# A change to a kernel

A Trainium2 kernel in raw Bass. Each change is traced through the code before it is run; then its result is given, and at the end why.

## The inputs

From the reference program:

~~~python
D_MODEL = 1024
BATCH = 1
SEQ = 256
DEPTH = 2
DEC_BATCH = 8
DEC_SEQ = 1
PAST_LEN = 1024
PAGE_SIZE = 128
N_A_LAYERS = DEPTH // 2
N_B_LAYERS = DEPTH - N_A_LAYERS
CHUNK = 128
D_SGU = 2 * D_MODEL
SGU_GROUPS = 8
SGU_GROUP_DIM = D_SGU // SGU_GROUPS
N_HEADS = 16
QK_NOPE_DIM = 128
QK_ROPE_DIM = 64
V_HEAD_DIM = 128
Q_LORA_RANK = 384
KV_LORA_RANK = 256
ROPE_THETA = 10000.0
D_FF = -(-8 * D_MODEL // (3 * 256)) * 256
ATTN_SCALE = (QK_NOPE_DIM + QK_ROPE_DIM) ** -0.5
EPS = 1e-6
Q_BLOCK = 128
kernel_name = "yoco_chunk_sgu_mla_decoder_step"
_drawn_inputs = setup_inputs
def setup_inputs(seed: int = 0) -> dict:
    key = jax.random.key(seed)
    ks = jax.random.split(key, 26)
    f32 = jnp.float32
    def w(k, shape, fan_in):
        return jax.random.normal(k, shape, f32) * fan_in ** -0.5
    def gain(k, shape):
        return 1.0 + 0.05 * jax.random.normal(k, shape, f32)
    n_pages = PAST_LEN // PAGE_SIZE
    n_used = DEC_BATCH * n_pages
    n_phys = n_used + max(1, n_used // 4)
    perm = jax.random.permutation(ks[3], n_phys)[:n_used]
    page_table = perm.reshape(DEC_BATCH, n_pages).astype(jnp.int32)
    return {
        "x_prompt": jax.random.normal(ks[0], (BATCH, SEQ, D_MODEL), f32),
        "x_sample": jax.random.normal(ks[1], (DEC_BATCH, DEC_SEQ, D_MODEL), f32),
        "cache_kv_latent": jax.random.normal(ks[2], (n_phys, PAGE_SIZE, KV_LORA_RANK), f32),
        "cache_k_rope": jax.random.normal(ks[4], (n_phys, PAGE_SIZE, QK_ROPE_DIM), f32),
        "page_table": page_table,
        "norm_mix": gain(ks[5], (DEPTH, D_MODEL)),
        "sgu_w_in": w(ks[6], (N_A_LAYERS, D_MODEL, 2 * D_SGU), D_MODEL),
        "sgu_v_norm": gain(ks[7], (N_A_LAYERS, D_SGU)),
        "sgu_w_s": 0.5 * w(ks[8], (N_A_LAYERS, SGU_GROUPS, CHUNK, CHUNK), CHUNK),
        "sgu_b_s": 1.0 + 0.1 * jax.random.normal(ks[9], (N_A_LAYERS, SGU_GROUPS, CHUNK), f32),
        "sgu_w_out": w(ks[10], (N_A_LAYERS, D_SGU, D_MODEL), D_SGU),
        "norm_ffn": gain(ks[11], (DEPTH, D_MODEL)),
        "ffn_w_in": w(ks[12], (DEPTH, D_MODEL, 2 * D_FF), D_MODEL),
        "ffn_w_out": w(ks[13], (DEPTH, D_FF, D_MODEL), D_FF),
        "kv_norm": gain(ks[14], (D_MODEL,)),
        "w_dkv": w(ks[15], (D_MODEL, KV_LORA_RANK + QK_ROPE_DIM), D_MODEL),
        "kv_latent_norm": gain(ks[16], (KV_LORA_RANK,)),
        "w_uk": w(ks[17], (KV_LORA_RANK, N_HEADS, QK_NOPE_DIM), KV_LORA_RANK),
        "w_uv": w(ks[18], (KV_LORA_RANK, N_HEADS, V_HEAD_DIM), KV_LORA_RANK),
        "w_dq": w(ks[19], (N_B_LAYERS, D_MODEL, Q_LORA_RANK), D_MODEL),
        "q_norm": gain(ks[20], (N_B_LAYERS, Q_LORA_RANK)),
        "w_uq": w(ks[21], (N_B_LAYERS, Q_LORA_RANK, N_HEADS * (QK_NOPE_DIM + QK_ROPE_DIM)), Q_LORA_RANK),
        "w_o": w(ks[22], (N_B_LAYERS, N_HEADS * V_HEAD_DIM, D_MODEL), N_HEADS * V_HEAD_DIM),
        "final_norm": gain(ks[23], (D_MODEL,)),
    }
def setup_inputs(seed=0):
    import zlib
    import numpy as np
    out = dict(_drawn_inputs(seed))
    spreads = {}
    factors = {'q_norm': 8.0}
    for name, (base, spread) in spreads.items():
        noise = np.random.default_rng([zlib.crc32(name.encode()), seed]).standard_normal(out[name].shape)
        drawn = base * np.exp(spread * noise) if base else spread * noise
        out[name] = __import__('jax').numpy.asarray(drawn.astype(out[name].dtype))
    for name, factor in factors.items():
        out[name] = (out[name] * factor).astype(out[name].dtype)
    return out
~~~

## The kernel

This version passes the check below. Parts that the changes do not touch are left out, as marked.

~~~python
from contextlib import ExitStack
import numpy as np
import concourse.bass as bass
from concourse import mybir
F32 = mybir.dt.float32
F32R = mybir.dt.float32r
I32 = mybir.dt.int32
ACT = mybir.ActivationFunctionType
ALU = mybir.AluOpType
AX = mybir.AxisListType.X
P = 128
D = 1024
NP_, NS = 256, 8
T = NP_ + NS
# ... lines 15 to 17 left out
GROUPS = 8
FF = 2816
KF = FF // P
H = 16
PAIRS = H // 2
LAT, ROPE, NOPE = 256, 64, 128
KL = LAT // P
# ... lines 25 to 31 stand in the diff
PAST = 1024
THETA = 10000.0
BLK = 8
SLAB = BLK * P
RING = 4
AHEAD = 3
BANKS = 4
FO = 3
STAGES = {}
_s = _n = 0
for _name, _chunks, _slabs in (("v", KS, KS), ("u", KS, KS), ("so", KD, 2 * KD), ("fi0", 2 * KF, 2 * KF),
                               ("fo0", KD, FO * KD), ("dq", KQ, KQ), ("kv", 4, 4), ("hd", 8 * PAIRS, 2 * PAIRS),
# ... lines 44 to 48 left out
NORMS = [("mix0", D, KD), ("v", DS, KS), ("ffn0", D, KD), ("mix1", D, KD), ("q", QR, KQ), ("lat", LAT, KL),
# ... lines 50 to 53 left out
STEPS = 5
def wait(eng, sem, c, i=0, k=0):
    if isinstance(i, int):
        if c + k * i > 0:
# ... lines 58 to 64 stand in the diff
            return c.enter_context(nc.sbuf_tensor(name, shape, dt))
        def sem(name):
            return ctx.enter_context(nc.semaphore(name))
        ps = ctx.enter_context(nc.psum_tensor("ps", [P, 8, 512], F32))
# ... lines 69 to 74 left out
        ident = sb("ident", [P, P])
        ones = sb("ones", [P, P])
        Ra = sb("Ra", [P, T])
        Rb = sb("Rb", [P, T])
        Rc = sb("Rc", [P, T])
        ms = sb("ms", [P, T])
        yr = sb("yr", [P, T])
        yy = sb("yy", [P, T])
        acc = sb("acc", [P, T])
        sq = sb("sq", [P, 2, T])
        tt = sb("tt", [P, 3, T])
# ... lines 86 to 88 left out
        gl = sb("gl", [P, KL, 1])
        gq = sb("gq", [P, KQ, 1])
        tab = sb("tab", [1, NS * PAGES], I32)
        G = {"mix0": 0, "mix1": 1, "ffn0": 2, "ffn1": 3, "kv": 4, "final": 5}
# ... lines 93 to 99 stand in the diff
            wshi = sb("wshi", [P, GROUPS, P], F32R, a)
            wslo = sb("wslo", [P, GROUPS, P], F32R, a)
            bsb = sb("bsb", [P, GROUPS, P], c=a)
            ws00 = sb("ws00", [P, GROUPS, 1], c=a)
            vn = sb("vn", [P, 2, NP_], c=a)
            vs = sb("vs", [P, KS, NS], c=a)
# ... lines 106 to 112 left out
        with ExitStack() as f:
# ... lines 114 to 116 left out
        uvhi = sb("uvhi", [P, H * KL, P], F32R)
        uvlo = sb("uvlo", [P, H * KL, P], F32R)
        cT = sb("cT", [P, KL, T])
        kr = sb("kr", [P, T])
# ... lines 121 to 130 stand in the diff
        rih = sb("rih", [P, 2, 2])
        ohi = sb("ohi", [P, H, T], F32R)
        olo = sb("olo", [P, H, T], F32R)
# ... lines 134 to 140 stand in the diff
            with ExitStack() as b1:
                uvraw = sb("uvraw", [P, H * KL, P], c=b1)
            with ExitStack() as b2:
                qnhi = sb("qnhi", [P, 2, T], F32R, b2)
                qnlo = sb("qnlo", [P, 2, T], F32R, b2)
                qrhi = sb("qrhi", [P, T], F32R, b2)
# ... lines 147 to 174 stand in the diff
        psum_read = sem("psum_read")
        sq_done, acc_done, sum_done, root_done, norm_step, rms_ready = map(
            sem, ("sq_done", "acc_done", "sum_done", "root_done", "norm_step", "rms_ready"))
        xhi_done, xlo_done = map(sem, ("xhi_done", "xlo_done"))
        gelu_done, wshi_done, wslo_done, vn_done, vs_done, vt_done, vthi_done, vtlo_done = map(
            sem, ("gelu_done", "wshi_done", "wslo_done", "vn_done", "vs_done", "vt_done", "vthi_done", "vtlo_done"))
        mix_done, mixr_done, mbs_done, gt_done, ghi_done, glo_done = map(
            sem, ("mix_done", "mixr_done", "mbs_done", "gt_done", "ghi_done", "glo_done"))
        silu_done, act_done, ahi_done, alo_done = map(sem, ("silu_done", "act_done", "ahi_done", "alo_done"))
        cqhi_done, cqlo_done, rope_step, kr_done, krz_done, krhi_done, krlo_done = map(
            sem, ("cqhi_done", "cqlo_done", "rope_step", "kr_done", "krz_done", "krhi_done", "krlo_done"))
        c_done, cthi_done, ctlo_done, cn_done, cnhi_done, cnlo_done, cns_done, rcs_done, uvhi_done, uvlo_done = map(
            sem, ("c_done", "cthi_done", "ctlo_done", "cn_done", "cnhi_done", "cnlo_done", "cns_done", "rcs_done",
                  "uvhi_done", "uvlo_done"))
        q_done, qnhi_done, qnlo_done, qr_done, qrhi_done, qrlo_done, qlhi_done, qs_done = map(
            sem, ("q_done", "qnhi_done", "qnlo_done", "qr_done", "qrhi_done", "qrlo_done", "qlhi_done", "qs_done"))
        sc_done, sm_done, max_done, nm_done, exp_done, ri_done, pn_done, pt_done, pthi_done, ptlo_done = map(
            sem, ("sc_done", "sm_done", "max_done", "nm_done", "exp_done", "ri_done", "pn_done", "pt_done",
# ... lines 193 to 211 stand in the diff
            sp.dma_start(h[:], xT.rearrange("(k p) t -> p k t", p=P)).then_inc(h_in, 16)
            sp.dma_start(gn[:].rearrange("p g k o -> p (g k o)"), gains).then_inc(gains_in, 16)
            def load(c, i=0, k=0):
                wait(sp, lo_ready, c - RING + 1, i, k)
                sp.dma_start(raw[:, c % RING, :], w_stream[i * k + c if k else c]).then_inc(raw_ready[c % RING], 16)
            for c in range(RING):
                load(c)
            sp.dma_start(tab[:], table).then_inc(tab_in, 16)
            first = (STAGES["wo"][0] + AHEAD + RING) // RING
            with sp.Fori(1, first) as i:
                for c in range(RING):
                    load(c, i, RING)
            done = first * RING
            for c in range(done, STAGES["wo"][0] + AHEAD + RING):
# ... lines 226 to 243 stand in the diff
            with sp.Fori(0, (SLABS - done) // RING) as i:
                for c in range(RING):
                    load(done + c, i, RING)
            for c in range(done + (SLABS - done) // RING * RING, SLABS):
                load(c)
            for m in range(0, KD, 2):
                sp.wait_ge(y_done, m + 2)
                sp.dma_start(y_out[:, m:m + 2, :], h[:, m:m + 2, :]).then_inc(y_saved, 16)
            sp.wait_ge(y_saved, 16 * KD // 2)
        @block.gpsimd
        def _(pool):
            pool.dma_start(gv[:].rearrange("p k o -> p (k o)"), v_gain).then_inc(sgu_in, 16)
# ... lines 256 to 260 left out
            pool.dma_start(gl[:].rearrange("p k o -> p (k o)"), lat_gain).then_inc(rope_in, 16)
            pool.dma_start(gq[:].rearrange("p k o -> p (k o)"), q_gain).then_inc(rope_in, 16)
            pool.memset(ones[:], 1.0).then_inc(const_done, 1)
            pool.memset(eps[:], EPS).then_inc(const_done, 1)
            pool.memset(ident[:], 0.0).then_inc(const_done, 1)
            pool.memset(mask[:], 0.0).then_inc(const_done, 1)
            pool.memset(masks[:], 0.0).then_inc(const_done, 1)
            pool.wait_ge(const_done, 5)
            pool.affine_select(out=ident[:], in_=ident[:], compare_op=ALU.not_equal, fill=1.0, base=0,
                               pattern=[[-1, P]], channel_multiplier=1).then_inc(const_done, 1)
            for at in (0, 2 * P):
                pool.affine_select(out=mask[:, at:at + P], in_=mask[:, at:at + P], compare_op=ALU.is_ge, fill=NEG,
# ... lines 273 to 279 stand in the diff
                               pattern=[[0, GROUPS], [1, P]], channel_multiplier=-1).then_inc(wsm_done, 1)
            pool.wait_ge(vs_done, KS)
            pool.dma_start(v_out, vs[:]).then_inc(v_saved, 16)
            wait(pool, slab_used, STAGES["dq"][0])
            pool.dma_start(uvraw[:], w_uv).then_inc(uv_in, 16)
            pool.wait_ge(c_done, KL)
# ... lines 286 to 291 stand in the diff
        def _(act):
            def split(c, i=0, k=0):
                if isinstance(i, int) and c + k * i >= SLABS:
# ... lines 295 to 297 left out
                act.activation(whi[:, c % RING, :], raw[:, c % RING, :], ACT.Copy).then_inc(hi_ready, 1)
            def square(q, m, src, i=0, k=0):
                wait(act, acc_done, ACC0[q] + m - 1, i, k)
                act.activation(sq[:, m % 2, :], src, ACT.Square).then_inc(sq_done, 1)
            def root(name):
# ... lines 303 to 305 left out
                act.activation(yr[:], ps[:, 4, 0:T], ACT.Sqrt, bias=eps[:, 0:1],
                               scale=1.0 / NORMS[q][1]).then_inc(root_done, 1)
            def prepare(name, m, i=0, k=0):
                at = i * k + m if k else m
# ... lines 310 to 312 left out
                act.activation(xhi[:, at, :], h[:, at, :], ACT.Copy,
                               scale=gn[:, G[name], at, :]).then_inc(xhi_done, 1)
                if name == "mix1":
                    act.activation(x2hi[:, at, :], h[:, at, :], ACT.Copy,
                                   scale=gn[:, G["kv"], at, :]).then_inc(xhi_done, 1)
# ... lines 318 to 420 left out
            def pair(p, i=0, k=0, q=True, back=True):
                hd = lambda e: 2 * p + e
                n = HD_N + 8 * p
                if back:
                    for e in range(2):
                        wait(act, nm_done, hd(e) - 1, i, 2 * k)
                        for part, (lo, hi_) in enumerate(((0, P), (P, 3 * P))):
                            act.activation(pr[:, e, lo:hi_], pr[:, e, lo:hi_], ACT.Exp, bias=nmh[:, e, part:part + 1],
                                           accum_out=rsh[:, e, part:part + 1]).then_inc(exp_done, 1)
# ... lines 430 to 456 left out
                if back:
                    for e in range(2):
                        wait(act, uv_done, hd(e) - 1, i, 2 * k)
                        act.activation(ohi[:, i * (2 * k) + (hd(e) - 2) if k else hd(e) - 2, 0:NP_], ps[:, 6 + e, 0:NP_],
                                       ACT.Copy).then_inc(ohi_done, 1)
            act.wait_ge(cn_done, 2)
            act.activation(cNhi[:].rearrange("p a b -> p (a b)"), ps[:, 6, :], ACT.Copy).then_inc(cnhi_done, 1)
            act.wait_ge(uv_in, 16)
            act.activation(uvhi[:], uvraw[:], ACT.Copy).then_inc(uvhi_done, 1)
            pair(0, back=False)
            pair(1)
            with act.Fori(0, PAIRS // 2 - 1) as i:
# ... lines 469 to 494 stand in the diff
            residual("wo", "ffn1", 2, 4, KD)
            ffn_in(1)
            residual("fo1", "final", FO, 4, KD)
            root("final")
        @block.vector
        def _(dve):
            def lo_of(out, full, hi):
                return dve.tensor_tensor(out, full, hi.bitcast(F32), ALU.subtract)
            def split(c, i=0, k=0):
                if isinstance(i, int) and c + k * i >= SLABS:
# ... lines 505 to 528 left out
            def prepare(name, m, i=0, k=0):
                at = i * k + m if k else m
# ... lines 531 to 612 left out
            def residual(stage, name, per, unroll):
                s0, n0 = STAGES[stage]
                def chunk(m, i, k):
                    at = i * k + m if k else m
# ... lines 617 to 661 left out
            for d in range(KQ):
                dve.wait_ge(slab_used, s0 + d + 1)
                scaled(tt[:, d, :], n0 + d, Ra)
# ... lines 665 to 667 left out
                dve.scalar_tensor_tensor(out=cqlo[:, d, :], in0=tt[:, d, :], scalar=gq[:, d, :],
                                         in1=cqhi[:, d, :].bitcast(F32), op0=ALU.mult,
                                         op1=ALU.subtract).then_inc(cqlo_done, 1)
            s0, n0 = STAGES["kv"]
            for e in range(2):
# ... lines 673 to 679 stand in the diff
                    scaled(cT[:, e, :], n0 + e, Ra)
                    split(s0 + e + AHEAD)
                    if e == 0:
                        inverse_root("q", Rb)
                    add_square(NQ["lat"], e)
                else:
                    scaled(tt[:, e - KL, :], n0 + e, Ra)
                    split(s0 + e + AHEAD)
            dve.wait_ge(psum_read, n0 + 4)
            dve.tensor_tensor(tt[:, 0, :], tt[:, 0, :], cosb[:], ALU.mult).then_inc(rope_step, 1)
            dve.tensor_tensor(tt[:, 1, :], tt[:, 1, :], sinb[:], ALU.mult).then_inc(rope_step, 1)
# ... lines 691 to 712 left out
            def pair(p, i=0, k=0, q=True, back=True):
                hd = lambda e: 2 * p + e
# ... lines 715 to 733 left out
                if q:
                    split(HD_S + 2 * p + AHEAD, i, 2 * k)
                    for e in range(2):
                        wait(dve, q_done, 6 * p + e + 1, i, 6 * k)
                        scaled(tt[:, e, :], n + e, Rb)
                    for e in range(2):
                        wait(dve, qnhi_done, hd(e) + 1, i, 2 * k)
                        lo_of(qnlo[:, e, :], tt[:, e, :], qnhi[:, e, :]).then_inc(qnlo_done, 1)
                    wait(dve, q_done, 6 * p + 3, i, 6 * k)
                    scaled(tt[:, 2, :], n + 2, ms)
                    wait(dve, q_done, 6 * p + 4, i, 6 * k)
                    scaled(sq[:, 0, :], n + 3, yy)
                    wait(dve, psum_read, n + 4, i, 8 * k)
                    dve.tensor_tensor(sq[:, 1, :], tt[:, 2, :], sq[:, 0, :], ALU.add).then_inc(qr_done, 1)
# ... lines 748 to 754 stand in the diff
                        wait(dve, pthi_done, hd(e) - 1, i, 2 * k)
                        lo_of(ptlo[:, e, :], ps[:, 6 + e, 0:3 * P], pthi[:, e, :]).then_inc(ptlo_done, 1)
                if q:
                    for e in range(2):
                        for c in range(KL):
                            bank = (n + 4 + 2 * e + c) % BANKS
                            wait(dve, qlhi_done, 4 * p + 2 * e + c + 1, i, 4 * k)
                            dve.tensor_copy(qsl[:, c, :, i * (2 * k) + hd(e) if k else hd(e)],
                                            ps[:, bank, NP_:T]).then_inc(qs_done, 1)
                            lo_of(qllo[:, e, c, :], ps[:, bank, 0:T], qlhi[:, e, c, :]).then_inc(psum_read, 1)
                if back:
                    for e in range(2):
                        wait(dve, olhi_done, hd(e) - 1, i, 2 * k)
                        lo_of(ollo[:, e].rearrange("p c k -> p (c k)"), ps[:, 6 + e, :],
# ... lines 769 to 771 left out
                if back:
                    for e in range(2):
                        wait(dve, ohi_done, hd(e) - 1, i, 2 * k)
                        at = i * (2 * k) + (hd(e) - 2) if k else hd(e) - 2
                        lo_of(olo[:, at, 0:NP_], ps[:, 6 + e, 0:NP_], ohi[:, at, 0:NP_]).then_inc(olo_done, 1)
            pair(0, back=False)
            pair(1)
            with dve.Fori(0, PAIRS // 2 - 1) as i:
# ... lines 780 to 829 stand in the diff
            residual("wo", "ffn1", 2, 4)
            ffn_in(1)
            residual("fo1", "final", FO, 4)
            inverse_root("final", Ra)
            for m in range(KD):
                dve.scalar_tensor_tensor(out=h[:, m, :], in0=h[:, m, :], scalar=gn[:, G["final"], m, :], in1=Ra[:],
                                         op0=ALU.mult, op1=ALU.mult).then_inc(y_done, 1)
        @block.tensor
        def _(pe):
# ... lines 839 to 842 left out
            def main(c, n, blocks, rhs, i=0, ks=0, kn=0, ready=None):
                wait(pe, psum_read, n - BANKS + 1, i, kn)
                out = ps[:, n % BANKS, 0:T]
                for b in range(blocks):
# ... lines 847 to 852 left out
                    last = passes(out, whi[:, s % RING, w], wlo[:, s % RING, w], *rhs(b), b == 0, b == blocks - 1)
# ... lines 854 to 871 left out
            def mix(u_, i):
                slot = u_ % 2
# ... lines 874 to 876 left out
                for a in range(2):
                    last = passes(ps[:, 7, a * P:a * P + P], vthi[:, slot, a, :], vtlo[:, slot, a, :],
                                  wshi[:, g, :], wslo[:, g, :], True, True)
                last.then_inc(mix_done, 1)
            def u_chunk(u_, i):
                first = isinstance(i, int) and u_ == 0
# ... lines 883 to 956 left out
            def scores(p, i=0, k=0):
                wait(pe, qrlo_done, p + 1, i, k)
                for e in range(2):
                    wait(pe, psum_read, HD_N + 8 * p + 6 + 2 * e, i, 8 * k)
                    wait(pe, sm_done, 2 * p + e - 1, i, 2 * k)
                    for lo, width, q0 in ((0, P, 0), (P, 2 * P, P)):
# ... lines 963 to 967 left out
                        last = passes(out, qrhi[:, qs], qrlo[:, qs], krzhi[:, e, 0:width], krzlo[:, e, 0:width],
                                      False, True)
                    last.then_inc(sc_done, 1)
            def turn(p, i=0, k=0):
                for e in range(2):
                    hd = 2 * p - 2 + e
                    wait(pe, pn_done, 2 * hd + 2, i, 4 * k)
                    wait(pe, olo_done, hd - 1, i, 2 * k)
                    for b in range(3):
                        last = pe.transpose(ps[:, 6 + e, b * P:b * P + P], pr[:, e, b * P:b * P + P], ident[:])
                    last.then_inc(pt_done, 1)
            def attend(p, i=0, k=0):
                for e in range(2):
                    wait(pe, ptlo_done, 2 * p - 1 + e, i, 2 * k)
                    for c in range(KL):
# ... lines 983 to 985 left out
                        last = passes(ps[:, 6 + e, c * NP_ + P:(c + 1) * NP_], cNhi[:, 1, w], cNlo[:, 1, w],
# ... lines 987 to 989 left out
            for kb in range(2):
                for c in range(KL):
                    last = pe.transpose(ps[:, 6, kb * LAT + c * P:kb * LAT + c * P + P], cT[:, c, kb * P:kb * P + P], ident[:])
            last.then_inc(cn_done, 1)
            for c in range(KL):
                last = pe.transpose(ps[0:NS, 7, c * P:c * P + P], cT[:, c, NP_:T], ident[:])
            last.then_inc(cn_done, 1)
            pe.wait_ge(cqlo_done, KQ)
            def out_of_latent(p, i=0, k=0):
                for e in range(2):
                    hd = 2 * p - 2 + e
                    wait(pe, ollo_done, hd + 1, i, 2 * k)
                    for c in range(KL):
                        last = passes(ps[:, 6 + e, 0:NP_], uvhi[:, 2 * hd + c, :], uvlo[:, 2 * hd + c, :],
# ... lines 1004 to 1013 left out
            for p in range(1, PAIRS):
# ... lines 1015 to 1018 left out
                scores(p)
                out_of_latent(p)
            turn(PAIRS)
# ... lines 1022 to 1085 stand in the diff
                    last = passes(ps[:, 0, hd * NS:hd * NS + NS], uvhi[:, 2 * hd + c, :], uvlo[:, 2 * hd + c, :],
                                  olshi[:, c, hd, :], olslo[:, c, hd, :], c == 0, c == KL - 1)
            last.then_inc(uvs_done, 1)
            pe.wait_ge(olos_done, 1)
# ... lines 1090 to 1092 left out
def _slabs(w, per_chunk):
    K, M = w.shape
    w = w.reshape(K // P, P, M // P, P).transpose(2, 0, 1, 3)
# ... lines 1096 to 1099 left out
def _rope_columns(w):
    half = ROPE // 2
    return w, np.concatenate([w[..., half:], w[..., :half]], axis=-1)
def kernel(**inputs):
# ... lines 1104 to 1111 left out
        both = np.stack([_slabs(w[:, :FF], 1), _slabs(w[:, FF:], 1)], axis=1)
# ... lines 1113 to 1128 left out
    w_stream = np.concatenate(parts, axis=0)
    assert w_stream.shape[0] == SLABS
    rows = lambda g: np.ascontiguousarray(g.reshape(-1, P).T)
    gains = np.stack([x["norm_mix"][0], x["norm_mix"][1], x["norm_ffn"][0], x["norm_ffn"][1], x["kv_norm"],
# ... lines 1133 to 1136 left out
    cos, sin = np.cos(angle).astype(f32), np.sin(angle).astype(f32)
    arrays = {
        "xT": np.concatenate([x["x_prompt"].reshape(NP_, D), x["x_sample"].reshape(NS, D)]).T,
        "w_stream": w_stream,
        "w_uv": x["w_uv"].reshape(KL, P, H, P).transpose(1, 2, 0, 3).reshape(P, H * KL, P),
        "gains": gains.reshape(6, KD, P).transpose(2, 0, 1).reshape(P, 6 * KD),
        "v_gain": rows(x["sgu_v_norm"][0]),
        "lat_gain": rows(x["kv_latent_norm"]),
        "q_gain": rows(x["q_norm"][0]),
        "wsT": x["sgu_w_s"][0].transpose(2, 0, 1),
        "ws00_in": np.broadcast_to(x["sgu_w_s"][0][:, 0, 0], (P, GROUPS)),
# ... lines 1148 to 1154 stand in the diff
    outs = {"y_out": (P, KD, T), "c_out": (P, KL, T), "kr_out": (ROPE, T), "v_out": (P, KS, NS)}
    nc = bacc.Bacc("TRN2", target_bir_lowering=False, num_devices=1)
    args = [nc.dram_tensor(k, a.shape, mybir.dt.from_np(a.dtype), kind="ExternalInput").ap() for k, a in arrays.items()]
    args += [nc.dram_tensor(k, shape, F32, kind="ExternalOutput").ap() for k, shape in outs.items()]
    build(nc, *args)
    r = run(nc, [arrays], core_ids=[0]).results[0]
    def tokens(a):
        return np.ascontiguousarray(a.transpose(2, 1, 0).reshape(a.shape[2], -1))
    y, c, v = tokens(r["y_out"]), tokens(r["c_out"]), tokens(r["v_out"])
    krot = np.ascontiguousarray(r["kr_out"].T)
    return (y[:NP_][None], y[NP_:][:, None], c[:NP_][None], krot[:NP_][None], c[NP_:][:, None], krot[NP_:][:, None],
            v[None, :, None])
~~~

## The check

Each version is built for the chip and then run in the instruction-level simulator with its race detector on. The run must end, and the outputs must be finite and agree with the reference within bounds. A version can fail by a data race, a semaphore race, a deadlock, NaN or inf, wrong values, a read of memory that it has not written, or a refusal by the build. The simulator fills memory that was never written with NaN and refuses most reads of bytes that still belong to an earlier tile. The race detector takes semaphore waits and drains, with what follows from them, as order. Queue order serves between TensorE's matmuls and transposes, except in the row-tile case below; on another engine it does not order a compute instruction's write after an earlier compute instruction's read, whatever the distance. It also counts as data races, when nothing orders them, two engines on one PSUM bank and 32-partition quadrant, reads included; two matmuls from different row tiles of one tiling mode into one bank and quadrant; and two Pool instructions in which different Q7 cores both read or both write the same 16 partitions, the cores being counted from each operand's start partition. A wait on an engine's compute instruction covers its earlier compute instructions. Most reads of SBUF or PSUM bytes last written under another tensor's name are refused, padding included.

## Change 1, to the kernel above

~~~diff
--- before.py
+++ after.py
@@ -25,7 +25,8 @@
 QR = 384
 KQ = QR // P
 PAGES, PHYS = 8, 80
-ROW = LAT + ROPE
+KEYT = LAT + ROPE
+HALF = PAGES // 2
 SCALE = float((NOPE + ROPE) ** -0.5)
 EPS = 1e-6
 NEG = -3.0e38
@@ -58,7 +59,7 @@
             eng.wait_ge(sem, c + k * i)
     else:
         eng.wait_ge(sem, i * k + c if k else c)
-def build(nc, xT, w_stream, w_uv, gains, v_gain, lat_gain, q_gain, wsT, ws00_in, bs, cosT, sinT, cache, table,
+def build(nc, xT, w_stream, w_uv, gains, v_gain, lat_gain, q_gain, wsT, ws00_in, bs, cosT, sinT, keysT, rows, table,
           y_out, c_out, kr_out, v_out):
     with ExitStack() as ctx:
         def sb(name, shape, dt=F32, c=ctx):
@@ -93,7 +94,7 @@
         cosb = sb("cosb", [P, T])
         sinb = sb("sinb", [P, T])
         mask = sb("mask", [P, 3 * P])
-        masks = sb("masks", [NS, NS, H])
+        masks = sb("masks", [H, NS, NS])
         with ExitStack() as a:
             v = sb("v", [P, KS, T], c=a)
             wsraw = sb("wsraw", [P, GROUPS, P], c=a)
@@ -121,10 +122,12 @@
         cThi = sb("cThi", [P, KL, NP_], F32R)
         cTlo = sb("cTlo", [P, KL, NP_], F32R)
         cNs = sb("cNs", [NS, LAT])
-        cNhi = sb("cNhi", [P, 2, LAT], F32R)
-        cNlo = sb("cNlo", [P, 2, LAT], F32R)
-        krzhi = sb("krzhi", [P, 2, NP_], F32R)
-        krzlo = sb("krzlo", [P, 2, NP_], F32R)
+        with ExitStack() as n:
+            cNhi = sb("cNhi", [P, 2, LAT], F32R, n)
+            cNlo = sb("cNlo", [P, 2, LAT], F32R, n)
+            krzhi = sb("krzhi", [P, 2, NP_], F32R, n)
+            krzlo = sb("krzlo", [P, 2, NP_], F32R, n)
+        rows0 = sb("rows0", [P, PAGES, LAT])
         mxh = sb("mxh", [P, 2, 2])
         nmh = sb("nmh", [P, 2, 2])
         rsh = sb("rsh", [P, 2, 2])
@@ -134,7 +137,7 @@
         x2hi = ohi[:, 0:KD, :]
         x2lo = olo[:, 0:KD, :]
         qsl = sb("qsl", [P, KL, NS, H])
-        qsr = sb("qsr", [P, NS, H])
+        qsr = sb("qsr", [P, 2, NS, H])
         with ExitStack() as b:
             cqhi = sb("cqhi", [P, KQ, T], F32R, b)
             cqlo = sb("cqlo", [P, KQ, T], F32R, b)
@@ -147,28 +150,38 @@
                 qrlo = sb("qrlo", [P, T], F32R, b2)
                 qlhi = sb("qlhi", [P, 2, KL, T], F32R, b2)
                 qllo = sb("qllo", [P, 2, KL, T], F32R, b2)
+                b2_end = sb("b2_end", [P, 1], c=b2)
                 pr = sb("pr", [P, 2, 3 * P], c=b2)
         pthi = xhi[:, 4:7, :].rearrange("p a b -> p (a b)")[:, 0:6 * P].rearrange("p (e k) -> p e k", e=2)
         ptlo = xlo[:, 4:7, :].rearrange("p a b -> p (a b)")[:, 0:6 * P].rearrange("p (e k) -> p e k", e=2)
         olhi = xhi[:, 0:4, :].rearrange("p a b -> p (a b)")[:, 0:8 * P].rearrange("p (e c k) -> p e c k", e=2, c=KL)
         ollo = xlo[:, 0:4, :].rearrange("p a b -> p (a b)")[:, 0:8 * P].rearrange("p (e c k) -> p e c k", e=2, c=KL)
-        NPG = PAGES + 1
-        page = sb("page", [P, 2, PAGES, ROW])
-        pgL = sb("pgL", [P, PAGES, KL, P])
-        pgR = sb("pgR", [ROPE, PAGES, P])
-        ss = sb("ss", [P, NPG, H])
-        pp = sb("pp", [P, NPG, H])
-        pm = sb("pm", [P, H])
-        psm = sb("psm", [P, H])
-        mxc = sb("mxc", [H, 1])
-        dg = sb("dg", [H, H])
-        ri = sb("ri", [P, H])
-        ols = tt[:, 0:1, 0:KL * H * NS].rearrange("p a (c h s) -> p (a c) h s", c=KL, h=H)
+        kt = sb("kt", [P, 2, PAGES, KEYT])
+        pr_end = sb("pr_end", [P, 2 * 3 * P + P // 2])
+        rows1 = sb("rows1", [P, PAGES, LAT])
+        row_of = (rows0, rows1)
+        qf = sb("qf", [P, 2, 4, H])
+        nm = sb("nm", [H, 2, 1])
+        rs = sb("rs", [H, 2, 3])
+        rt = sb("rt", [H, 2, 1])
+        ri = sb("ri", [H, 2, 1])
+        mxs = sb("mxs", [H, 2, 1])
+        mxn = sb("mxn", [H, NS, 1])
+        nsc = sb("nsc", [H, NS, NS])
+        probs = (sq[0:H].rearrange("p a t -> p (a t)")[:, 0:HALF * P],
+                 tt[0:H].rearrange("p a t -> p (a t)")[:, 0:HALF * P])
+        probs_new = tt[0:H].rearrange("p a t -> p (a t)")[:, HALF * P:HALF * P + NS]
+        pT = yr[:, 0:PAGES * H].rearrange("p (g h) -> p g h", g=PAGES)
+        pT_new = yr[0:NS, PAGES * H:(PAGES + 1) * H]
+        os_ = (ms[0:H, 0:LAT], yy[0:H, 0:LAT])
+        ns_row = tt[0:NS, 2, 0:NS * H]
+        ols = Rc[:, 0:NS * KL * H].rearrange("p (s x) -> p s x", s=NS)
         olshi = xhi[:, 7:8, 0:KL * H * NS].rearrange("p a (c h s) -> p (a c) h s", c=KL, h=H)
         olslo = xlo[:, 7:8, 0:KL * H * NS].rearrange("p a (c h s) -> p (a c) h s", c=KL, h=H)
         raw_ready = [sem(f"raw_ready{r}") for r in range(RING)]
         h_in, gains_in, sgu_in, rope_in, uv_in, tab_in = map(sem, ("h_in", "gains_in", "sgu_in", "rope_in", "uv_in", "tab_in"))
-        page_ready = [sem(f"page_ready{r}") for r in range(2)]
+        keys_ready = [sem(f"keys_ready{r}") for r in range(2)]
+        rows_ready = [sem(f"rows_ready{r}") for r in range(2)]
         v_saved, ckr_saved, y_saved = map(sem, ("v_saved", "ckr_saved", "y_saved"))
         const_done, wsm_done = map(sem, ("const_done", "wsm_done"))
         hi_ready, lo_ready, slab_used = map(sem, ("hi_ready", "lo_ready", "slab_used"))
@@ -193,19 +206,19 @@
                   "pthi_done", "ptlo_done"))
         pv_done, olhi_done, ollo_done, uv_done, ohi_done, olo_done = map(
             sem, ("pv_done", "olhi_done", "ollo_done", "uv_done", "ohi_done", "olo_done"))
-        tr_done, ev_act, ev_dve, ssc_done, ssr_done, pm_done, mxt_done, mxc_done, dg_done, mxb_done = map(
-            sem, ("tr_done", "ev_act", "ev_dve", "ssc_done", "ssr_done", "pm_done", "mxt_done", "mxc_done",
-                  "dg_done", "mxb_done"))
-        sub_done, sexp_done, psm_done, ssum_done, sri_done, spv_done, ols_done, olshi_done, olslo_done = map(
-            sem, ("sub_done", "sexp_done", "psm_done", "ssum_done", "sri_done", "spv_done", "ols_done", "olshi_done",
-                  "olslo_done"))
+        snT_done, snr_done, snt_done, nsc_done, mxn_done, qsr_done, qf_done = map(
+            sem, ("snT_done", "snr_done", "snt_done", "nsc_done", "mxn_done", "qsr_done", "qf_done"))
+        ssc_done, mxs_done, snm_done, sexp_done, srt_done, sri_done, spt_done, ptc_done, spv_done, os_done = map(
+            sem, ("ssc_done", "mxs_done", "snm_done", "sexp_done", "srt_done", "sri_done", "spt_done", "ptc_done",
+                  "spv_done", "os_done"))
+        olt_done, ols_done, olshi_done, olslo_done = map(sem, ("olt_done", "ols_done", "olshi_done", "olslo_done"))
         uvs_done, ohis_done, olos_done, y_done = map(sem, ("uvs_done", "ohis_done", "olos_done", "y_done"))
         X0 = {"mix0": 0, "ffn0": KD, "mix1": 2 * KD, "ffn1": 4 * KD}
         HD_S, HD_N = STAGES["hd"]
-        def turned(b):
-            if b < 4:
-                return (pgL[:, 2 * b:2 * b + 2].rearrange("p a c k -> p (a c k)"), ps[:, b, :])
-            return (pgR[:, 4 * (b - 4):4 * (b - 4) + 4].rearrange("p a k -> p (a k)"), ps[0:ROPE, b, :])
+        def pages_of(e, t, i, out, source, ready):
+            for g in range(PAGES):
+                at = e.value_load(tab[0:1, bass.ds(i * (2 * PAGES) + (t * PAGES + g), 1)], min_val=0, max_val=PHYS - 1)
+                e.dma_start(out[:, g, :], source[at]).then_inc(ready, 16)
         block = ctx.enter_context(nc.Block())
         @block.sync
         def _(sp):
@@ -226,18 +239,15 @@
                 load(c)
             done = STAGES["wo"][0] + AHEAD + RING
             sp.wait_ge(tab_in, 16)
-            wait(sp, olo_done, H)
-            def load_pages(t, i):
-                wait(sp, spv_done, t - 1, i, 2)
-                for g in range(PAGES):
-                    at = sp.value_load(tab[0:1, bass.ds(i * (2 * PAGES) + (t * PAGES + g), 1)],
-                                       min_val=0, max_val=PHYS - 1)
-                    sp.dma_start(page[:, t, g, :], cache[at]).then_inc(page_ready[t], 16)
+            sp.wait_ge(sc_done, H)
+            def load_keys(t, i):
+                wait(sp, ssc_done, t - 1, i, 2)
+                pages_of(sp, t, i, kt[:, t], keysT, keys_ready[t])
             for t in range(2):
-                load_pages(t, 0)
+                load_keys(t, 0)
             with sp.Fori(1, NS // 2) as i:
                 for t in range(2):
-                    load_pages(t, i)
+                    load_keys(t, i)
             while done % RING:
                 load(done)
                 done += 1
@@ -273,7 +283,7 @@
                                    base=0, pattern=[[-1, P]], channel_multiplier=1).then_inc(const_done, 1)
             for sign in (1, -1):
                 pool.affine_select(out=masks[:], in_=masks[:], compare_op=ALU.is_ge, fill=NEG, base=0,
-                                   pattern=[[-sign, NS], [0, H]], channel_multiplier=sign).then_inc(const_done, 1)
+                                   pattern=[[-sign, NS], [sign, NS]], channel_multiplier=0).then_inc(const_done, 1)
                 pool.wait_ge(const_done, 9 if sign == 1 else 10)
             pool.wait_ge(sgu_in, 64)
             pool.affine_select(out=wsraw[:], in_=wsraw[:], compare_op=ALU.is_ge, fill=0.0, base=0,
@@ -286,6 +296,16 @@
             pool.dma_start(c_out, cT[:]).then_inc(ckr_saved, 16)
             pool.wait_ge(kr_done, 1)
             pool.dma_start(kr_out, kr[0:ROPE, :]).then_inc(ckr_saved, 16)
+            pool.wait_ge(tab_in, 16)
+            def load_rows(t, i):
+                wait(pool, spv_done, t - 1, i, 2)
+                pages_of(pool, t, i, row_of[t], rows, rows_ready[t])
+            pool.wait_ge(pv_done, H)
+            for t in range(2):
+                load_rows(t, 0)
+            with pool.Fori(1, NS // 2) as i:
+                for t in range(2):
+                    load_rows(t, i)
             pool.wait_ge(v_saved, 16)
             pool.wait_ge(ckr_saved, 32)
         @block.scalar
@@ -469,26 +489,29 @@
                 for p in (2, 3):
                     pair(p, i, 2)
             pair(PAIRS, q=False)
-            def sample(t, i, new=True, back=True):
-                if new:
-                    for b in (0, 2, 4):
-                        wait(act, tr_done, 6 * t + b + 1, i, 12)
-                        evacuate(act, b).then_inc(ev_act, 1)
-                if back:
-                    wait(act, sub_done, t, i, 2)
-                    wait(act, spv_done, t - 1, i, 2)
-                    act.activation(pp[:], ss[:], ACT.Exp).then_inc(sexp_done, 1)
-            def evacuate(e, b):
-                out, src = turned(b)
-                return e.activation(out, src, ACT.Copy)
+            def exponentials(t, i):
+                wait(act, snm_done, t + 1, i, 2)
+                wait(act, spt_done, t, i, 2)
+                for half in range(2):
+                    act.activation(probs[half], ps[0:H, 2 * t + half, :], ACT.Exp, bias=nm[:, t, :], scale=SCALE,
+                                   accum_out=rs[:, t, half:half + 1]).then_inc(sexp_done, 1)
+                act.activation(probs_new, nsc[:, i * 2 + t, :], ACT.Exp, bias=nm[:, t, :], scale=SCALE,
+                               accum_out=rs[:, t, 2:3]).then_inc(sexp_done, 1)
+            def take_out(t, i):
+                o = t % 2
+                wait(act, olt_done, t + 1, i, 2)
+                act.activation(ols[:, i * 2 + t, :], ps[:, 7 - 3 * o, 0:KL * H],
+                               ACT.Copy).then_inc(ols_done, 1)
             for t in range(2):
-                sample(t, 0, back=t > 0)
+                exponentials(t, 0)
             with act.Fori(1, NS // 2) as i:
                 for t in range(2):
-                    sample(t, i)
-            sample(NS, 0, new=False)
+                    exponentials(t, i)
+                    take_out(t - 2, i)
+            take_out(NS - 2, 0)
+            take_out(NS - 1, 0)
             act.wait_ge(ols_done, NS)
-            act.activation(olshi, ols, ACT.Copy).then_inc(olshi_done, 1)
+            act.activation(olshi, ols.rearrange("p s (c h) -> p c h s", c=KL), ACT.Copy).then_inc(olshi_done, 1)
             act.wait_ge(uvs_done, 1)
             act.activation(ohi[:, :, NP_:T], ps[:, 0, 0:H * NS].rearrange("p (a b) -> p a b", a=H),
                            ACT.Copy).then_inc(ohis_done, 1)
@@ -673,7 +696,7 @@
                 other = slice(64 * (1 - e), 64 * (1 - e) + 64)
                 dve.memset(krzhi[other, e, :].bitcast(F32), 0.0).then_inc(krz_done, 1)
                 dve.memset(krzlo[other, e, :].bitcast(F32), 0.0).then_inc(krz_done, 1)
-            dve.memset(qsr[ROPE:P], 0.0).then_inc(qs_done, 1)
+            dve.memset(qsr[ROPE:P, 0], 0.0).then_inc(qs_done, 1)
             for e in range(4):
                 dve.wait_ge(slab_used, s0 + e + 1)
                 if e < KL:
@@ -748,7 +771,7 @@
                     wait(dve, qrhi_done, p + 1, i, k)
                     lo_of(qrlo[:], sq[:, 1, :], qrhi[:]).then_inc(qrlo_done, 1)
                     for e in range(2):
-                        dve.tensor_copy(qsr[0:ROPE, :, i * (2 * k) + hd(e) if k else hd(e)],
+                        dve.tensor_copy(qsr[0:ROPE, 0, :, i * (2 * k) + hd(e) if k else hd(e)],
                                         sq[64 * e:64 * e + 64, 1, NP_:T]).then_inc(qs_done, 1)
                 if back:
                     for e in range(2):
@@ -780,50 +803,58 @@
                 for p in (2, 3):
                     pair(p, i, 2)
             pair(PAIRS, q=False)
-            dve.memset(ss[:, PAGES, :], NEG).then_inc(ssr_done, 1)
-            dve.wait_ge(ssr_done, 1)
-            def sample(t, i, new=True, back=True):
-                if new:
-                    for b in (1, 3, 5):
-                        wait(dve, tr_done, 6 * t + b + 1, i, 12)
-                        out, src = turned(b)
-                        dve.tensor_copy(out, src).then_inc(ev_dve, 1)
-                if back:
-                    wait(dve, mxt_done, t, i, 2)
-                    dve.tensor_reduce(mxc[:], ps[0:H, 7, 0:P], AX, ALU.max).then_inc(mxc_done, 1)
-                    wait(dve, mxc_done, t, i, 2)
-                    dve.tensor_scalar(dg[:], ident[0:H, 0:H], mxc[:, 0:1], None, ALU.mult).then_inc(dg_done, 1)
-                    wait(dve, mxb_done, t, i, 2)
-                    dve.tensor_tensor(ss[:], ss[:], ps[:, 7, P:P + H].unsqueeze(1).broadcast_to([P, NPG, H]),
-                                      ALU.subtract).then_inc(sub_done, 1)
-                    wait(dve, sexp_done, t, i, 2)
-                    dve.tensor_reduce(psm[:], pp[:].rearrange("p g a -> p a g"), AX, ALU.add).then_inc(psm_done, 1)
-                    wait(dve, ssum_done, t, i, 2)
-                    dve.reciprocal(ri[:], ps[:, 7, P + H:P + 2 * H]).then_inc(sri_done, 1)
-                    wait(dve, sri_done, t, i, 2)
-                    wait(dve, spv_done, t, i, 2)
-                    dve.tensor_tensor(ols[:, :, :, i * 2 + t - 1],
-                                      ps[:, 6, 256:256 + KL * H].rearrange("p (c a) -> p c a", c=KL),
-                                      ri[:].unsqueeze(1).broadcast_to([P, KL, H]), ALU.mult).then_inc(ols_done, 1)
-                if new:
-                    wait(dve, ssc_done, t + 1, i, 2)
-                    if back:
-                        dve.memset(ss[:, PAGES, :], NEG).then_inc(ssr_done, 1)
-                        wait(dve, ssr_done, 3 * t + 1, i, 6)
-                    dve.tensor_scalar(ss[:, 0:PAGES, :].rearrange("p g a -> p (g a)"), ps[:, 6, 0:PAGES * H], SCALE, None,
-                                      ALU.mult).then_inc(ssr_done, 1)
-                    dve.scalar_tensor_tensor(out=ss[0:NS, PAGES, :], in0=ps[0:NS, 6, PAGES * H:NPG * H], scalar=SCALE,
-                                             in1=masks[:, i * 2 + t, :], op0=ALU.mult, op1=ALU.add).then_inc(ssr_done, 1)
-                    wait(dve, ssr_done, 3 * t + 3, i, 6)
-                    dve.tensor_reduce(pm[:], ss[:].rearrange("p g a -> p a g"), AX, ALU.max).then_inc(pm_done, 1)
-            for t in range(2):
-                sample(t, 0, back=t > 0)
+            dve.wait_ge(qs_done, 6 * PAIRS + 1)
+            dve.memset(qsr[0:ROPE, 1], 0.0).then_inc(qsr_done, 1)
+            dve.tensor_copy(qsr[ROPE:P, 1], qsr[0:ROPE, 0]).then_inc(qsr_done, 1)
+            dve.wait_ge(snT_done, 1)
+            dve.tensor_copy(ns_row, ps[0:NS, 4, 0:NS * H]).then_inc(snr_done, 1)
+            dve.wait_ge(snt_done, 1)
+            dve.tensor_tensor(nsc[:].rearrange("p a b -> p (a b)"), ps[0:H, 5, 0:NS * NS],
+                              masks[:].rearrange("p a b -> p (a b)"), ALU.add).then_inc(nsc_done, 1)
+            dve.wait_ge(nsc_done, 1)
+            dve.tensor_reduce(mxn[:].rearrange("p a b -> p (a b)"), nsc[:], AX, ALU.max).then_inc(mxn_done, 1)
+            dve.wait_ge(mxn_done, 1)
+            dve.wait_ge(qsr_done, 2)
+            def queries_of(t, i):
+                wait(dve, ssc_done, t - 1, i, 2)
+                at = i * 2 + t
+                dve.tensor_copy(qf[:, t, 0:KL, :], qsl[:, :, at, :]).then_inc(qf_done, 1)
+                dve.tensor_copy(qf[:, t, KL:4, :], qsr[:, :, at, :]).then_inc(qf_done, 1)
+            def maximum(t, i):
+                o = t % 2
+                wait(dve, ssc_done, t + 1, i, 2)
+                dve.tensor_reduce(mxs[:, o, :], ps[0:H, 2 * o:2 * o + 2, :].rearrange("p b k -> p (b k)"), AX,
+                                  ALU.max).then_inc(mxs_done, 1)
+                wait(dve, mxs_done, t + 1, i, 2)
+                dve.tensor_scalar(nm[:, o, :], mxs[:, o, :], mxn[:, i * 2 + t, :], -SCALE, ALU.max, ALU.mult).then_inc(snm_done, 1)
+            def rest(t, i):
+                o = t % 2
+                wait(dve, spt_done, t + 1, i, 2)
+                wait(dve, spv_done, t, i, 2)
+                dve.tensor_copy(pT, ps[:, 5, 0:PAGES * H].rearrange("p (g h) -> p g h", g=PAGES)).then_inc(ptc_done, 1)
+                dve.tensor_copy(pT_new, ps[0:NS, 5, PAGES * H:(PAGES + 1) * H]).then_inc(ptc_done, 1)
+                dve.tensor_reduce(rt[:, o, :], rs[:, o, :], AX, ALU.add).then_inc(srt_done, 1)
+                wait(dve, srt_done, t + 1, i, 2)
+                dve.reciprocal(ri[:, o, :], rt[:, o, :]).then_inc(sri_done, 1)
+                wait(dve, sri_done, t + 1, i, 2)
+                wait(dve, spv_done, t + 1, i, 2)
+                dve.tensor_scalar(os_[o], ps[0:H, 6, o * LAT:(o + 1) * LAT], ri[:, o, :], None,
+                                  ALU.mult).then_inc(os_done, 1)
+            queries_of(0, 0)
+            queries_of(1, 0)
+            maximum(0, 0)
             with dve.Fori(1, NS // 2) as i:
-                for t in range(2):
-                    sample(t, i)
-            sample(NS, 0, new=False)
+                queries_of(0, i)
+                maximum(-1, i)
+                rest(-2, i)
+                queries_of(1, i)
+                maximum(0, i)
+                rest(-1, i)
+            maximum(NS - 1, 0)
+            rest(NS - 2, 0)
+            rest(NS - 1, 0)
             dve.wait_ge(olshi_done, 1)
-            lo_of(olslo, ols, olshi).then_inc(olslo_done, 1)
+            lo_of(olslo, ols.rearrange("p s (c h) -> p c h s", c=KL), olshi).then_inc(olslo_done, 1)
             dve.wait_ge(ohis_done, 1)
             lo_of(olo[:, :, NP_:T], ps[:, 0, 0:H * NS].rearrange("p (a b) -> p a b", a=H),
                   ohi[:, :, NP_:T]).then_inc(olos_done, 1)
@@ -1022,64 +1053,70 @@
             attend(PAIRS)
             out_of_latent(PAIRS)
             pe.wait_ge(qs_done, 6 * PAIRS + 1)
-            def turn_pages(t, i, slot):
-                wait(pe, page_ready[slot], 16 * PAGES * (t // 2 + 1), i, 16 * PAGES)
-                wait(pe, ev_act, 3 * t, i, 6)
-                wait(pe, ev_dve, 3 * t, i, 6)
-                for b in range(4):
-                    for z in range(4):
-                        last = pe.transpose(ps[:, b, z * P:z * P + P],
-                                            page[:, slot, 2 * b + z // 2, z % 2 * P:z % 2 * P + P], ident[:])
-                    last.then_inc(tr_done, 1)
+            new = slice(NP_, T)
+            for c in range(KL):
+                pe.matmul(ps[0:NS, 4, 0:NS * H], cT[:, c, new], qsl[:, c].rearrange("p s h -> p (s h)"), start=c == 0,
+                          stop=False)
+            pe.matmul(ps[0:NS, 4, 0:NS * H], kr[:, new], qsr[:, 0].rearrange("p s h -> p (s h)"), start=False,
+                      stop=True).then_inc(snT_done, 1)
+            pe.wait_ge(snr_done, 1)
+            for s in range(NS):
+                last = pe.transpose(ps[0:H, 5, s * NS:(s + 1) * NS], ns_row[:, s * H:(s + 1) * H], ident[0:NS, 0:NS])
+            last.then_inc(snt_done, 1)
+            def sample_scores(t, i):
+                wait(pe, qf_done, 2 * t + 2, i, 4)
+                wait(pe, keys_ready[t], 16 * PAGES, i, 16 * PAGES)
+                wait(pe, sexp_done, 3 * t - 3, i, 6)
                 for b in range(2):
-                    for z in range(4):
-                        last = pe.matmul(ps[0:ROPE, 4 + b, z * P:z * P + P], page[:, slot, 4 * b + z, LAT:ROW], ident[:],
-                                         start=True, stop=True)
-                    last.then_inc(tr_done, 1)
-            def sample_scores(t, i):
-                s = i * 2 + t
-                wait(pe, ev_act, 3 * t + 3, i, 6)
-                wait(pe, ev_dve, 3 * t + 3, i, 6)
-                wait(pe, ols_done, t - 1, i, 2)
-                wait(pe, pm_done, t, i, 2)
+                    g = slice(HALF * b, HALF * b + HALF)
+                    out = ps[0:H, 2 * t + b, :].rearrange("p (g k) -> p g k", g=HALF)
+                    for c in range(KL):
+                        pe.matmul(out, qf[:, t, c, :], kt[:, t, g, c * P:(c + 1) * P], start=c == 0, stop=False)
+                    for z in range(2):
+                        last = pe.matmul(out[:, :, z * ROPE:(z + 1) * ROPE], qf[:, t, KL + z, :], kt[:, t, g, LAT:KEYT],
+                                         start=False, stop=z == 1)
+                last.then_inc(ssc_done, 1)
+            def turned(out, src, first):
+                if first:
+                    return pe.matmul(out, src, ident[0:H, 0:H], start=True, stop=True)
+                return pe.transpose(out, src, ident[0:H, 0:H])
+            def turn_probs(t, i):
+                wait(pe, sexp_done, 3 * t + 3, i, 6)
+                if isinstance(i, int) and t == 0:
+                    pe.wait_ge(nsc_done, 1)
+                wait(pe, ptc_done, 2 * t, i, 4)
                 for g in range(PAGES):
-                    out = ps[:, 6, g * H:g * H + H]
-                    for c in range(KL):
-                        pe.matmul(out, pgL[:, g, c, :], qsl[:, c, s, :], start=c == 0, stop=False)
-                    pe.matmul(out, pgR[:, g, :], qsr[0:ROPE, s, :], start=False, stop=True)
-                out = ps[0:NS, 6, PAGES * H:NPG * H]
+                    turned(ps[:, 5, g * H:(g + 1) * H], probs[g // HALF][:, g % HALF * P:(g % HALF + 1) * P], g == 0)
+                pe.transpose(ps[0:NS, 5, PAGES * H:(PAGES + 1) * H], probs_new, ident[0:H, 0:H]).then_inc(spt_done, 1)
+            def sample_attend(t, i):
+                o = t % 2
+                wait(pe, rows_ready[o], 16 * PAGES * (t // 2 + 1), i, 16 * PAGES)
+                wait(pe, ptc_done, 2 * t + 2, i, 4)
+                wait(pe, os_done, t, i, 2)
+                out = ps[0:H, 6, o * LAT:(o + 1) * LAT]
+                for g in range(PAGES):
+                    pe.matmul(out, pT[:, g, :], row_of[o][:, g, :], start=g == 0, stop=False)
+                pe.matmul(out, pT_new, cNs[:], start=False, stop=True).then_inc(spv_done, 1)
+            def turn_out(t, i):
+                wait(pe, os_done, t + 1, i, 2)
                 for c in range(KL):
-                    pe.matmul(out, cT[:, c, NP_:T], qsl[:, c, s, :], start=c == 0, stop=False)
-                pe.matmul(out, kr[:, NP_:T], qsr[:, s, :], start=False, stop=True).then_inc(ssc_done, 1)
-            def sample_max(t, i):
-                wait(pe, pm_done, t, i, 2)
-                pe.transpose(ps[0:H, 7, 0:P], pm[:], ident[:]).then_inc(mxt_done, 1)
-                wait(pe, dg_done, t, i, 2)
-                pe.matmul(ps[:, 7, P:P + H], ones[0:H, :], dg[:], start=True, stop=True).then_inc(mxb_done, 1)
-            def sample_attend(t, i, slot):
-                wait(pe, psm_done, t, i, 2)
-                pe.matmul(ps[:, 7, P + H:P + 2 * H], ones[:], psm[:], start=True, stop=True).then_inc(ssum_done, 1)
-                for c in range(KL):
-                    out = ps[:, 6, 256 + c * H:256 + c * H + H]
-                    w = slice(c * P, c * P + P)
-                    for g in range(PAGES):
-                        pe.matmul(out, page[:, slot, g, w], pp[:, g, :], start=g == 0, stop=False)
-                    last = pe.matmul(out, cNs[:, w], pp[0:NS, PAGES, :], start=False, stop=True)
-                last.then_inc(spv_done, 1)
-            def sample(t, i, back=True):
-                turn_pages(t, i, t % 2)
-                if back:
-                    sample_max(t, i)
-                sample_scores(t, i)
-                if back:
-                    sample_attend(t, i, (t - 1) % 2)
-            for t in range(2):
-                sample(t, 0, back=t > 0)
+                    last = turned(ps[:, 7 - 3 * (t % 2), c * H:(c + 1) * H], os_[t % 2][:, c * P:(c + 1) * P], c == 0)
+                last.then_inc(olt_done, 1)
+            sample_scores(0, 0)
+            sample_scores(1, 0)
+            turn_probs(0, 0)
+            sample_attend(0, 0)
             with pe.Fori(1, NS // 2) as i:
                 for t in range(2):
-                    sample(t, i)
-            sample_max(NS, 0)
-            sample_attend(NS, 0, 1)
+                    sample_scores(t, i)
+                    turn_probs(t - 1, i)
+                    turn_out(t - 2, i)
+                    sample_attend(t - 1, i)
+            turn_probs(NS - 1, 0)
+            turn_out(NS - 2, 0)
+            sample_attend(NS - 1, 0)
+            pe.wait_ge(ols_done, NS - 2)
+            turn_out(NS - 1, 0)
             pe.wait_ge(olslo_done, 1)
             for hd in range(H):
                 for c in range(KL):
@@ -1148,7 +1185,10 @@
         "bs": np.broadcast_to(x["sgu_b_s"][0].reshape(-1), (P, GROUPS * P)),
         "cosT": np.concatenate([cos] * 4),
         "sinT": np.concatenate([-sin, sin] * 2),
-        "cache": np.concatenate([x["cache_kv_latent"], x["cache_k_rope"]], axis=-1),
+        "keysT": np.concatenate(
+            [x["cache_kv_latent"].reshape(PHYS, P, KL, P).transpose(0, 3, 2, 1).reshape(PHYS, P, LAT),
+             x["cache_k_rope"].reshape(PHYS, 2, P // 2, ROPE).transpose(0, 1, 3, 2).reshape(PHYS, P, ROPE)], axis=-1),
+        "rows": x["cache_kv_latent"],
         "table": x["page_table"].reshape(1, NS * PAGES),
     }
     arrays = {k: np.ascontiguousarray(a) for k, a in arrays.items()}
~~~

### Trace

1. Hunks in order.
- Constants: `KEYT`=320, `HALF`=4; `build` takes `keysT`, `rows`.
- `masks` becomes [16,8,8].
- `cNhi/cNlo/krzhi/krzlo` go into a closed stack; `rows0` [128,8,256] follows it. `qsr` becomes [128,2,8,16].
- `b2_end` pad, `kt`, `pr_end`, `rows1`, `qf`, `nm`, `rs`, `rt`, `ri`, `mxs`, `mxn`, `nsc`; views into `sq`, `tt`, `yr`, `ms`, `yy`, `Rc`; new semaphores; `pages_of`.
- SP: keys after `sc_done`, `ssc_done`.
- Pool: mask pattern; rows after `pv_done`, `spv_done`.
- ACT: `exponentials` (banks 0-3), `take_out` (banks 7/4).
- DVE: `qsr` halves, `nsc`, `queries_of`, `maximum`, `rest` (banks 0-6).
- PE: new-token scores (banks 4, 5), `sample_scores`, `turn_probs`, `sample_attend`, `turn_out`.
- Host: `keysT`, `rows`.

2. `rows0` overlay. The closed stack holds 2048+2048+2048+2048 = 8192 bytes per partition, and `rows0` is 8·256·4 = 8192. Pool waits `pv_done >= 16`, the last `attend`, which reads `cN*`. The last `scores` reading `krz*` is earlier on PE, so that wait covers it.

3. `kt` overlay. `kt` is 2·8·320·4 = 20480 bytes from the base of stack `b`. With T=264 (1056 bytes a row): `cqhi/cqlo` 6336, `qnhi/qnlo` 4224, `qrhi/qrlo` 2112, `qlhi/qllo` 8448. The sum is 21120, so `kt` ends 640 bytes short of `b2_end`, which lies ahead of `pr`. SP now waits only `sc_done >= 16`, and the last `scores(7)` follows every PE read of these tensors and their writers through `qrlo_done` and `psum_read`. `kt`+`pr_end` = 20480+3328 = 23808, while `pr` spans about 21124 to 24196 (alignment not printed). `rows1` then starts some 390 bytes before the end of `pr`. Is that a race? `rows1` is loaded after `pv_done >= 16`; `attend(8)` waits `ptlo_done`, which follows `turn(8)`, the last reader of `pr`. Ordered.

4. Slot counts. PE order by sample s: scores 0, 1, probs 0, attend 0, then scores s, probs s-1, out s-2, attend s-1. SP reloads `kt[:, t]` for s after `ssc_done >= s-1`, the scores of s-2 in the same slot. Pool reloads rows after `spv_done >= s-1`. `keys_ready[t]` needs 128·(i+1), and the next batch is issued only after `ssc_done`, which follows that wait. In `sample_attend(-1, i=1)`: o=1, -1//2+1=0, wait 128 on `rows_ready[1]` for s=1. For `(0, i=1)`: 128+128=256 for s=2. Tail s=7: 128·4=512. All correct.

5. Score banks. Sample s uses banks 2(s%2), +1. `sample_scores` for s waits `sexp_done >= 3s-3`, all three exponentials of s-2. `maximum(s-2)` precedes those via `snm_done`. ACT reads the banks only after `snm_done >= s+1`, so DVE and ACT never share them. For s=0,1, the earlier users of banks 0-3 are DVE head reads ahead of `qf_done`, and ACT reads covered by `qlhi_done`.

6. Score accumulation. Each bank gets `start=True` once over 512 columns and partitions 0-15, then the rope halves add on columns z·64. `keysT` puts keys 0-63 on partitions 0-63 and keys 64-127 on 64-127; `qsr[:,0]` is zero above 64 and `qsr[:,1]` zero below. The values match.

7. `nm`, `mxs`, `rs`. `maximum(s)` overwrites `nm[:, s%2]`, read by the exponentials of s-2. It waits `ssc_done >= s+1`, and that PE group waited `sexp_done >= 3s-3`. `rs[:, s%2]` is written by exp(s) and read by `rest(s-2)`. The DVE order in the loop is max(2i-1), rest(2i-2), max(2i), rest(2i-1), so rest(s-2) precedes max(s), and exp(s) waits `snm_done >= s+1`. In the tail rest(5) precedes max(7). Closed.

8. `probs` and `pT`. exp(s) waits `spt_done >= s`, the turn of s-1. `turn_probs(s)` waits `ptc_done >= 2s` for bank 5. `rest(s)` waits `spv_done >= s` before rewriting `pT`. `probs_new` sits at flat columns 512-519 of `tt`; `ns_row` at 528-655, so they are disjoint. `sq` holds 528 ≥ 512 columns. The DVE reads of `sq[..,1,NP_:T]` precede `snm_done`.

9. Bank 6. `sample_attend(s)` writes quadrant 0 after `os_done >= s`, so DVE's read for s-1 is over; DVE reads after `spv_done >= s+1`. `os_[o]` is rewritten in rest(s) while `turn_out(s-2)` read it; `turn_out(s-2)` is issued before `sample_attend(s-1)`, and rest(s) waits `spv_done >= s`. For s=7, `turn_out(5)` precedes attend(6). Covered.

10. First PE writes to banks 4-7 after the head loop. Bank 4 was last read by DVE in the head pairs (lines left out) before `uv_done` work. Bank 5's write waits `snr_done`, issued by DVE after `pair(PAIRS)`, so all later PE writes to 6 and 7 follow the last `olo_done` read. The bank 4 matmul waits only `qs_done >= 49`; the head scores it may overlap were read before `turn(8)` via `pn_done`.

11. Banks 7 and 4 in `turn_out`. Sample s writes bank 7 (even) or 4 (odd); `take_out(s)` on ACT reads it after `olt_done >= s+1`. What orders `turn_out(s)` after `take_out(s-2)`? `turn_out` waits only `os_done >= s+1`. ACT order: exp0, exp1, exp2, take0, exp3, take1, exp4, take2, and so on. In the loop `turn_out(s)` follows `turn_probs(s+1)`, which waits `sexp_done >= 3(s+1)+3`, exp(s+1). take(s-2) comes after exp(s) and before exp(s+1), so the wait covers it: s=2 needs take0, before exp3; s=5 needs take3, before exp6. Tail: `turn_probs(7)` waits exp7, which follows take4, so `turn_out(6)` is safe.

12. The last trip. `turn_out(7)` writes bank 4, last read by `take_out(5)`. ACT order at i=3: exp6, take4, exp7, take5. take5 comes after exp7, so `sexp_done >= 24` does not cover it. The added line is `pe.wait_ge(ols_done, NS - 2)`, value 6. Increments come from take0..take5, so 6 is reached exactly by take5. Closed by that line.

13. Deadlock. take(s) needs `turn_out(s)`, which needs rest(s), hence attend(s), probs(s), exp(s), and follows probs(s+1), needing exp(s+1), which ACT issues before take(s). `queries_of(s)` needs scores(s-2). max(2i) needs scores(2i), which PE issues after attend(2i-2); rest(2i-2) precedes it on DVE and supplies `ptc_done`. `turn_out(2i-2)` needs `os_done` from that rest. scores(2i+1) needs `queries_of(1, i)`, after rest(2i-2), which needs only attend(2i-2). No cycle.

14. Mask and layout. Two selects keep a==b and fill NEG elsewhere; the Pool waits between them remain. Score+NEG is finite; SCALE·NEG gives exp 0. `nsc[h, s, key]` comes from transposing `ns_row[key, s·16+h]`, diagonal kept. `ols[:, s]` holds (c h), rearranged to c h s. Bank 0's write ahead of `uvs_done` waits `olslo_done`, after max(7) and rest(7); `Rc`, `ms`, `yy`, `yr` have earlier users in lines left out, and `ms`, `yy`, `yr` later ones.

15. Neighbours and legality. `qsr[ROPE:P, 1]` copies from partitions 0-63 after `qs_done >= 49`. Pointer scalar `mxn` and the `mxs` input both start at partition 0. The 8-partition transposes and `pT_new` matmul share a bank with 128- or 16-row matmuls; all start at partition 0, so the row tile is the same one. `take_out` and `exponentials` index with `i * 2 + t`, legal as elsewhere by register expression; Pool `value_load` with a dynamic DMA source is new, and the Trainium skill does not say whether it builds. SBUF grows by roughly 8 KiB of `rows0` overlay-free zero, with `kt`+pad+`rows1` = 32000 against about 33 KiB removed.

16. Forecast. Every new buffer and bank reuse closes on a printed wait or a chain of them. The riskiest access is `turn_out(7)` into bank 4, closed by `pe.wait_ge(ols_done, NS - 2)`; next is `rows1` over the tail of `pr`, closed by `pool.wait_ge(pv_done, H)`. Residual risk lies in the Pool dynamic loads and in left-out users of the borrowed views. The version is expected to pass.

Verdict before the run: it passes the check (chance of passing: 62 in 100).

### Result

The version passed the check.

## Why change 1 passed

A near version failed with a data race:

~~~text
PsumBankConflict: PSUM bank conflict (core 0): PE WRITE(ps) and the earlier Activation READ(ps) both use PSUM bank 7, partitions 0-31, and nothing orders them: the earlier instruction is Activation instruction #472 and engine PE is only synchronized with Activation instructions through #471.
Prior Instruction I-2396 : ACT Activation out=[dt.float32@Rc_set:R[Activation_tmp_2394][[264, 128], [1, 32]]] in=[dt.float32@ps_set+3584:[[4096, 128], [1, 32]], 0, 1, 0] func=ActivationFunctionType.Copy  update:S[ols_done]++1
[cut]
~~~

From that version to this one:

~~~diff
--- before.py
+++ after.py
@@ -501,5 +501,5 @@
                 o = t % 2
                 wait(act, olt_done, t + 1, i, 2)
-                act.activation(ols[:, i * 2 + t, :], ps[:, 7, o * KL * H:(o + 1) * KL * H],
+                act.activation(ols[:, i * 2 + t, :], ps[:, 7 - 3 * o, 0:KL * H],
                                ACT.Copy).then_inc(ols_done, 1)
             for t in range(2):
@@ -1093,5 +1093,5 @@
                 wait(pe, rows_ready[o], 16 * PAGES * (t // 2 + 1), i, 16 * PAGES)
                 wait(pe, ptc_done, 2 * t + 2, i, 4)
-                wait(pe, os_done, t - 1, i, 2)
+                wait(pe, os_done, t, i, 2)
                 out = ps[0:H, 6, o * LAT:(o + 1) * LAT]
                 for g in range(PAGES):
@@ -1101,6 +1101,5 @@
                 wait(pe, os_done, t + 1, i, 2)
                 for c in range(KL):
-                    at = (t % 2 * KL + c) * H
-                    last = turned(ps[:, 7, at:at + H], os_[t % 2][:, c * P:(c + 1) * P], c == 0)
+                    last = turned(ps[:, 7 - 3 * (t % 2), c * H:(c + 1) * H], os_[t % 2][:, c * P:(c + 1) * P], c == 0)
                 last.then_inc(olt_done, 1)
             sample_scores(0, 0)
~~~

The weakest place is the PSUM hand-off from `turn_out` on PE to `take_out` on ACT. The Trainium skill ("PSUM — Partial Sum Buffer") states that two engines on one bank and quadrant collide even at disjoint columns. The message applies the same rule.

ACT issues exp2, take0, exp3, take1 and so on. `turn_out(s)` has no wait on `ols_done` in the loop. It inherits `sexp_done >= 3(s+1)+3` from `turn_probs(s+1)`, which covers take(s-2) but not take(s-1), issued just after exp(s+1).

The near version put both parities in bank 7, at `o * KL * H`. The message shows a `Copy` of 32 columns from `ps_set+3584` (7·512, an even sample) that increments `ols_done`. It is #472, while PE is synchronized through #471, one instruction short. The pair is likely take0 against `turn_out(1)`, whose inherited wait is `sexp_done >= 9`.

With `ps[:, 7 - 3 * (t % 2), ...]` and `7 - 3 * o`, consecutive samples alternate between banks 7 and 4. From s=2 on, the last reader of the written bank is then take(s-2). The third changed line, `wait(pe, os_done, t, i, 2)`, concerns DVE's reads of bank 6 and does not order ACT's; `turn_out(s-1)`, issued before `sample_attend(s)`, already waits for that count in both versions. For s=7, take5 follows exp7, and `pe.wait_ge(ols_done, NS - 2)` (6, reached by take5) orders it; a version without that line was not run. Behaviour on the chip: not run.

The trace in hindsight. Steps 11 and 12 decided it: they order `turn_out(s)` after take(s-2), which suffices because the banks alternate.

Step 15 is false in "SBUF grows by roughly 8 KiB of `rows0`": by step 2, its 8192 bytes replace the closed stack's 8192, a growth of 0. For bank 4's first write, step 10 rests on left-out lines.

Steps 5 (samples 0 and 1) and 14 (`Rc`, `ms`, `yy`, `yr`) also rest on left-out lines, and step 3 on unprinted alignment. The pass settles these, and the Pool `value_load` with a dynamic DMA source, for the build and simulator only.

To carry over. Where PE writes and another engine reads alternating PSUM slots in a pipelined loop, list the reader's issue order and check that the wait PE inherits covers the last reader of the whole bank and quadrant, not only of the same columns. Recheck the tail after the loop, where the inherited wait can fall one instruction short.
